# A change to a kernel

A Trainium2 kernel in raw Bass. Each change is traced through the code before it is run; then its result is given, and at the end why.

## The inputs

From the reference program:

~~~python
D_MODEL = 1024
BATCH = 1
SEQ = 512
DEPTH = 1
DEC_BATCH = 8
DEC_SEQ = 4
PAST_LEN = 2048
PAGE_SIZE = 128
SSM_WIDTH = D_MODEL // 2
SSM_GROUP = 16
SSM_GROUPS = SSM_WIDTH // SSM_GROUP
SSM_STATE = 64
NSA_HEADS = 8
HEAD_DIM = 64
NSA_WIDTH = NSA_HEADS * HEAD_DIM
NSA_KV = 2
NSA_REP = NSA_HEADS // NSA_KV
KV_WIDTH = NSA_KV * HEAD_DIM
BLK = 64
N_SEL = 16
WINDOW = 512
Q_CHUNK = 64
ROT_DIM = HEAD_DIM // 4
ROPE_THETA = 500000.0
MEM_LEN = 256
X_HEADS = 4
X_HEAD_DIM = 128
X_WIDTH = X_HEADS * X_HEAD_DIM
D_FF = 4 * D_MODEL
N_IN = SSM_WIDTH + NSA_WIDTH + 6 * KV_WIDTH + 3 * NSA_HEADS + 2 * D_MODEL
EPS = 1e-6
NEG_INF = -1e30
FORCE_SCORE = 1e4
F32 = jnp.float32
kernel_name = 'hybrid_s5_nsa_decode_step'
~~~

The reference program's inputs, by name, type and shape:

~~~text
x_prompt: float32 [1, 512, 1024]
x_sample: float32 [8, 4, 1024]
cache_nsa_kv: float32 [1, 160, 128, 4, 2, 64]
cache_win_kv: float32 [1, 8, 512, 2, 2, 64]
state_ssm: float32 [1, 8, 32, 64, 2]
cache_mem_kv: float32 [1, 8, 256, 2, 4, 128]
page_table: int32 [8, 16]
mem_prompt: float32 [1, 256, 1024]
g_mix_pre: float32 [1, 1024]
w_in: float32 [1, 1024, 3864]
ssm_lam_re: float32 [1, 32, 64]
ssm_lam_im: float32 [1, 32, 64]
ssm_log_dt: float32 [1, 32]
ssm_b_re: float32 [1, 32, 64, 16]
ssm_b_im: float32 [1, 32, 64, 16]
ssm_c_re: float32 [1, 32, 16, 64]
ssm_c_im: float32 [1, 32, 16, 64]
ssm_d: float32 [1, 512]
w_glu: float32 [1, 512, 512]
b_glu: float32 [1, 512]
cmp_pe_k: float32 [1, 64, 64]
w_cmpk1: float32 [1, 4096, 64]
w_cmpk2: float32 [1, 64, 64]
cmp_pe_v: float32 [1, 64, 64]
w_cmpv1: float32 [1, 4096, 64]
w_cmpv2: float32 [1, 64, 64]
w_br_ssm: float32 [1, 512, 1024]
w_br_nsa: float32 [1, 512, 1024]
w_out: float32 [1, 1024, 1024]
g_mix_post: float32 [1, 1024]
g_x_pre: float32 [1, 1024]
g_mem: float32 [1, 1024]
w_xq: float32 [1, 1024, 512]
w_xk: float32 [1, 1024, 512]
w_xv: float32 [1, 1024, 512]
w_xo: float32 [1, 512, 1024]
g_x_post: float32 [1, 1024]
g_mlp_pre: float32 [1, 1024]
w_up: float32 [1, 1024, 4096]
w_down: float32 [1, 4096, 1024]
g_mlp_post: float32 [1, 1024]
~~~

## The kernel

This version passes the check below. Parts that the changes do not touch are left out, as marked.

~~~python
import math
from contextlib import ExitStack
import numpy as np
import concourse.bass as bass
from concourse import mybir
F32 = mybir.dt.float32
F32R = mybir.dt.float32r
I32 = mybir.dt.int32
ALU = mybir.AluOpType
ACT = mybir.ActivationFunctionType
AX = mybir.AxisListType
P = 128
D = 1024
KD = D // P
TP, DB, DQ = 512, 8, 4
TS = DB * DQ
TOK = TP + TS
HALF = TOK // 2
NT = 5
# ... lines 20 to 23 left out
GP = G_SSM // 2
L = 8
NCH = TP // L
UROWS = NCH + 2 * DB
YROWS = NCH + DB
# ... lines 29 to 31 left out
WIN = 512
WT = WIN // P
# ... lines 34 to 44 left out
for _name, _n in (("ident", P), ("cos", NT * 8), ("sin", NT * 8), ("causal", P), ("cadd", 4 * 8), ("cmul", 4 * 8),
                  ("newadd", NG2 * TS), ("winadd", DQ), ("rows4", P), ("spread", NG2 * P), ("hmask", NH),
# ... lines 47 to 49 left out
CW = _w
def constants():
    c = np.zeros((P, CW), np.float32)
# ... lines 53 to 57 left out
    put("ident", np.eye(P))
# ... lines 59 to 61 left out
    pos[:, 4] = PAST + p % DQ
# ... lines 63 to 74 left out
    new = np.full((P, NG2, DB, DQ), NEG)
    for gg in range(NG2):
        for j in range(DQ):
# ... lines 78 to 80 left out
    put("winadd", np.where(np.arange(DQ)[None, :] > i[:, None], 0.0, NEG))
    put("rows4", (p[:, None] // 4) == (p[None, :] // 4))
    sp = np.zeros((TS, NG2, P))
    for gg in range(NG2):
        sp[(gg * 4 + b) * DQ + i, gg, p] = 1.0
# ... lines 86 to 90 left out
def hybrid_decoder_layer(nc, A, O):
    (y_prompt, y_sample, kv_prompt, kv_sample, win_prompt, win_sample, ssm_prompt, ssm_sample, mem_kv_prompt) = O
# ... lines 93 to 96 left out
    with ctx:
        sems = {}
        def sem(name):
            if name not in sems:
                sems[name] = ctx.enter_context(nc.semaphore(name))
            return sems[name]
# ... lines 103 to 108 left out
        page_ids = ctx.enter_context(nc.sbuf_tensor("page_ids", [1, DB * PAGES], I32))
# ... lines 110 to 119 left out
        consts = place(CW)
# ... lines 121 to 133 left out
        vc = place(DB * P).rearrange("p (b c) -> p b c", b=DB)
# ... lines 135 to 141 left out
        def C(name):
            o, n = _C[name]
            return consts[:, o:o + n]
        ident = C("ident")
# ... lines 146 to 150 left out
        psum = ctx.enter_context(nc.psum_tensor("banks", [P, 8, 512], F32))
        def bank(b, cols=512, at=0, rows=P):
            return psum[0:rows, b, at:at + cols]
        x_a = place(NT * D, R + 13312).rearrange("p (t c) -> p t c", t=NT)
# ... lines 155 to 158 left out
        eps = sm(1)
        ssq = sm(16)
        rms = sm(16)
# ... lines 162 to 178 left out
        c_in = place(512, R + 7680).rearrange("p (z g c) -> p z g c", z=2, g=GP)
# ... lines 180 to 195 left out
        h0raw = sm(256)
        hfp = sm(2 * GP).rearrange("p (z g) -> p z g", z=2)
        hfs = sm(2 * DB * GP).rearrange("p (z b g) -> p z b g", z=2, b=DB)
# ... lines 199 to 215 left out
        def cmp_arrived(cu):
            return sum(n * PAGES // 2 for c, (_, _, n) in enumerate(cmp_units[:cu + 1]) if c % 2 == cu % 2)
# ... lines 218 to 243 left out
        s_sel = place(PAST + TS, R + 5176)
        s_win = place(WIN + TS, R + 7256)
# ... lines 246 to 249 left out
        qbd = place(256, R + 25920).rearrange("p (b c) -> p b c", b=DB)
# ... lines 251 to 274 left out
        qz = place(DB * XH * 32, att0 + 7168).rearrange("p (b h c) -> p b h c", b=DB, h=XH)
# ... lines 276 to 348 left out
        index = {name: i for i, (name, _) in enumerate(chunks)}
        arrived, _n = [], [0] * RING
        for i, (_, parts) in enumerate(chunks):
# ... lines 352 to 397 left out
        def sample_head(h):
            b0 = pair_bank(("SO", 0))
            return psum[:, b0:b0 + 2, h * P:(h + 1) * P].rearrange("p s (j r) -> p s j r", r=32)[:, :, :, h * DQ:(h + 1) * DQ]
# ... lines 401 to 403 left out
        n_out = [0]
        STEPS = 4 * 4 * 4
        DN0 = index[("down", 0)] - SP0
        def h_tiles(t):
            p = (t % 16 * 2 + 4) % 32
            return hid0[:, p:p + 2, :]
        def store(eng, dst, src):
            eng.dma_start(dst, src).then_inc(outs_done, 16)
            n_out[0] += 16
        CMP1_AT = [7 + 8 * cu for cu in range(CU)]
        CMP2_AT = [at + 3 for at in CMP1_AT]
        assert CMP2_AT[-1] < 64
# ... lines 416 to 425 stand in the diff
            "scalar":
                "dt_ready sines pc_exp spT_out",
            "gpsimd":
                "x_zeroed mhalf_set eps_set zrow_set U_zeroed w1_zeroed qbd_zeroed qz_zeroed",
        }
        step_of = {n: (f"{e}_steps_done", i + 1) for e, names in once.items() for i, n in enumerate(names.split())}
        signalled = {}
        def step(name):
            return sem(step_of[name][0]), step_of[name][1]
        def signal(ins, name, n=1):
            if name in step_of:
                s, at = step_of[name]
                assert signalled.get(s, 0) == at - 1, (name, signalled)
                signalled[s] = at
                ins.then_inc(sem(s), 1)
            else:
                ins.then_inc(sem(name), n)
# ... lines 443 to 451 left out
        def tile_rows(t):
            return P if t < 4 else TS
# ... lines 454 to 458 left out
        def cmp_pages(eng, cu, half):
# ... lines 460 to 465 left out
            with eng.Fori(0, n * PAGES // 16) as n8:
                pages = page_numbers(eng, n8 * 8 + (s0 * PAGES + at))
                for i, page in enumerate(pages):
                    eng.dma_start(ck[cu][:, bass.ds(n8 * 8 + (at + i), 1), :],
                                  A["cache_nsa_kv"][0][bass.ds(page, 1), :, v].rearrange("n p g d -> p n (g d)"))\
                        .then_inc(sem(f"cmp_pages_{cu % 2}_{half}"), 16)
# ... lines 472 to 480 left out
                        eng.dma_start(kv_pg[:, b, kc * 4 + i:kc * 4 + i + 1, :],
                                      A["cache_nsa_kv"][0][bass.ds(page, 1), :, 2:4].rearrange("n p z g d -> p n (z g d)"))\
                            .then_inc(sem(f"kv_in_{kc}"), 16)
        block = ctx.enter_context(nc.Block())
        @block.sync
        def _(sp):
            nxt = [0]
            def weights(n=1):
                for _ in range(n):
                    i = nxt[0]
                    nxt[0] += 1
                    if i >= RING:
# ... lines 493 to 508 stand in the diff
            sp.dma_start(lamrow[0:GP, 2, 0:2], A["ssm_log_dt"][0].rearrange("(g m) -> g m", m=2))\
                .then_inc(sem("lam_in"), 16)
            for z, n in enumerate(("ssm_b_re", "ssm_b_im")):
                v = A[n][0].rearrange("(g m) s c -> m s g c", m=2)
                for m in range(2):
                    sp.dma_start(b_in[m * 64:m * 64 + 64, z], v[m]).then_inc(sem("bc_in"), 16)
            for z, n in enumerate(("ssm_c_re", "ssm_c_im")):
                v = A[n][0].rearrange("(a g m) c s -> a g c m s", a=2, m=2)
                for a in range(2):
                    for g in range(8):
                        sp.dma_start(c_raw[g * 16:g * 16 + 16, z, a, :].rearrange("c (m s) -> c m s", m=2), v[a, g])\
                            .then_inc(sem("bc_in"), 16)
            sp.dma_start(drow[:, :], A["ssm_d"][0].partition_broadcast(P)).then_inc(sem("bc_in"), 16)
            sp.dma_start(h0raw[:, :], A["state_ssm"][0].rearrange("b (g m) s z -> (b g) (m s z)", m=2))\
# ... lines 523 to 528 left out
            weights(9)
            store_gate(6)
            store_gate(7)
            weights(1)
            store_gate(8)
            store_gate(9)
            weights(1)
            store_gate(10)
            store_gate(11)
            weights(1)
            sp.wait_ge(sem("pages_in"), 16)
            cache = A["cache_nsa_kv"][0]
            for cu in range(CU):
# ... lines 542 to 552 left out
                if cu == 1:
                    weights(1)
                if cu % 3 == 0:
                    pe = A[("cmp_pe_k", "cmp_pe_v")[cu // 3]][0]
                    for h in range(2):
                        for g in range(2):
                            sp.dma_start(ck[cu][h * 64:h * 64 + 64, NP0 + 4, g * 64:g * 64 + 64], pe)\
                                .then_inc(sem("pe_in"), 16)
                if cu == 0:
                    for v2, name in enumerate(("w_cmpk2", "w_cmpv2")):
                        for h in range(2):
                            sp.dma_start(w2[h * 64:h * 64 + 64, v2, :], A[name][0]).then_inc(sem("w2_in"), 16)
            win = A["cache_win_kv"][0]
            for gg in range(NG2):
# ... lines 567 to 577 stand in the diff
            sp.wait_ge(sem("nsa_s_out"), NG2)
            for j in range(2):
                sp.wait_ge(sem(f"gates_out_{j}"), 16 * 3)
            for m in EARLY:
                sp.dma_start(g0_tiles[m] if m < 8 else g1[:, m - 8], gate_dram[(m - 6) * P:(m - 5) * P, :])\
                    .then_inc(sem("gates_in"), 16)
            sp.dma_start(gP[:, :], A["g_mix_post"][0].partition_broadcast(P)).then_inc(sem("gP_in"), 16)
            sp.dma_start(gX[:, :], A["g_x_pre"][0].partition_broadcast(P)).then_inc(sem("gX_in"), 16)
            weights(index[("outA", 3)] - nxt[0])
            def keys(b):
                if b >= 3:
                    sp.wait_ge(sem("kxs_T"), b - 2)
                sp.dma_start(kslots[b % 3], A["cache_mem_kv"][0, b, :, 0].rearrange("(t p) h d -> p t (h d)", p=P))\
# ... lines 591 to 594 left out
            sp.dma_start(x[0:TS, 4, :], A["x_sample"].rearrange("b q c -> (b q) c")).then_inc(sem("x2_in"), 16)
            for b in range(3):
                keys(b)
            weights(index[("xoA", 1)] - nxt[0])
            for b in range(3, 5):
                keys(b)
            weights(2)
            for b in range(5, DB):
                keys(b)
            sp.wait_ge(sem("late_mm"), late_at[("SS", 1)] + 1)
            for b in range(DB):
                if b == 4:
                    sp.wait_ge(sem("kxs_T"), DB)
# ... lines 608 to 612 left out
            sp.dma_start(gX[:, :], A["g_mlp_pre"][0].partition_broadcast(P)).then_inc(sem("gX_in"), 16)
            weights(index[("down", 6)] - nxt[0])
            sp.wait_ge(sem("late_mm"), len(late))
            sp.dma_start(gb2[:, :], A["g_mlp_post"][0].partition_broadcast(P)).then_inc(sem("gb2_in"), 16)
            weights(len(chunks) - nxt[0])
            sp.wait_ge(sem("y_done"), NT)
            sp.dma_start(y_prompt[0].rearrange("(t p) c -> p t c", p=P), x[:, 0:4, :]).then_inc(sem("y_stored"), 16)
            sp.dma_start(y_sample.rearrange("b q c -> (b q) c"), x[0:TS, 4, :]).then_inc(sem("y_stored"), 16)
            sp.wait_ge(sem("y_stored"), 32)
        @block.gpsimd
        def _(pool):
            signal(pool.memset(x_a[:, 4, :], 0.0), "x_zeroed")
            signal(pool.memset(mhalf, -0.5), "mhalf_set")
# ... lines 626 to 639 stand in the diff
                             (win_prompt[0, 0].rearrange("(t p) z g d -> p t (z g d)", p=P), kvt[:, 0:4, 512:768])):
                pool.dma_start(dst, src).then_inc(sem("kv_stored"), 16)
            for_b = win_sample[0].rearrange("b n z g d -> b n (z g d)")
            pool.dma_start(for_b[:, WIN - DQ:WIN, :], kvt[0:TS, 4, 512:768]).then_inc(sem("kv_stored"), 16)
            pool.wait_ge(*step("q_read"))
            signal(pool.memset(U[64:UROWS], 0.0), "U_zeroed")
            pool.wait_ge(*step("U_zeroed"))
            pool.wait_ge(sem("us_out"), 32)
            us_s = us_dram[TP:TOK].rearrange("(b q) c -> b q c", q=DQ)
            pool.dma_start(U[0:NCH], us_dram[0:TP].rearrange("(n j) c -> n j c", j=L)).then_inc(sem("U_in"), 16)
            pool.dma_start(U[NCH:NCH + DB, 0:DQ], us_s).then_inc(sem("U_in"), 16)
            pool.dma_start(U[NCH + DB:UROWS, DQ:L], us_s).then_inc(sem("U_in"), 16)
# ... lines 652 to 657 left out
            store(pool, ssm_prompt[0, 0].rearrange("(g m) s z -> g (m s z)", m=2), hout[0:GP, 0:256])
            store(pool, ssm_sample[0].rearrange("b (g m) s z -> (b g) (m s z)", m=2), hout[:, 256:512])
# ... lines 660 to 672 left out
            def inverse_rms(n):
                for _ in range(n):
                    e = rms_n[0]
                    rms_n[0] += 1
                    n_rows = TS if squares[e][1] == 4 else P
# ... lines 678 to 698 left out
        def _(pe):
# ... lines 700 to 713 left out
            def chunk(name, k, n):
                i = index[name]
                pe.wait_ge(w_sem[i % RING], arrived[i])
                return slot(i, k, n)
            def prenorm_T(tag, tiles, b0=4):
                for t in tiles:
                    pe.wait_ge(sem("tokens_normed"), normed[tag] + t + 1)
                    if t >= 2:
                        pe.wait_ge(sem("xT_out"), normed[tag] + t - 1)
                    n = tile_rows(t) if tag != "mem" else P
                    src = memn if tag != "mix" else xn
                    for k in range(KD):
# ... lines 726 to 732 stand in the diff
            pe.wait_ge(*step("gains_ready"))
            pe.wait_ge(sem("xT_out"), NT)
            def back(m):
                M = 24 if m == 14 else P
                pe.wait_ge(sem("lin_out"), done_unit(("in", m)))
                if m >= 2:
                    pe.wait_ge(sem("tok_ready"), m - 1)
                f = fT[:, m % 2]
                for t in range(NT):
                    n = tile_rows(t)
                    ins = pe.transpose(bank(4 + 2 * (m % 2) + t // 4, M, (t % 4) * P, rows=n),
                                       f[0:M, tok0(t):tok0(t) + n], ident[0:M, 0:M])
                signal(ins, "back_T")
            def gates(ms):
                for m in ms:
                    c = chunk(("gate", m // 2), KD, 256)
                    linear(("gate", m), lambda k: c[:, k, (m % 2) * P:(m % 2) * P + P], actT, KD)
            for m in range(15):
                c = chunk(("in", m // 2), KD, 256 if m < 14 else 24)
                if m == 14:
# ... lines 753 to 777 stand in the diff
            for n in range(8):
                if n == 0:
                    pe.wait_ge(*step("bp_ready"))
                if n >= 2:
                    pe.wait_ge(sem("m1_out"), n - 1)
                for i in range(4):
                    q = n * 4 + i
                    ins = pe.transpose(bank(4 + n % 2, P, i * P), BP[:, q // GP, q % GP], ident)
                signal(ins, "m1_T")
            for g in range(GP):
                for z in range(2):
                    ins = mm(bank(6, 32, g * 32), BP[:, z, g], cblk[:, z, g], start=(z == 0), stop=(z == 1))
            signal(ins, "lags_mm")
            pe.wait_ge(*step("roped"))
# ... lines 792 to 794 left out
            for i, s in enumerate(srcs):
                if i >= 2:
                    pe.wait_ge(sem("qk_out"), i - 1)
                for t in range(4):
                    pe.transpose(bank(4 + i % 2, P, t * P), s[:, t, :], ident)
                ins = pe.transpose(bank(7, TS, i * TS), s[0:TS, 4, :], ident[0:TS, 0:TS])
# ... lines 801 to 805 left out
            for n in range(6):
                if n >= 2:
                    pe.wait_ge(sem("ut_out"), n - 1)
                for g in range(n * 6, min(n * 6 + 6, G_SSM)):
                    ins = pe.transpose(bank(6 + n % 2, UROWS, (g - n * 6) * UROWS),
                                       U2[g // 16][0:UROWS, g % 16, :], ident[0:UROWS, 0:UROWS])
# ... lines 812 to 819 left out
            signal(ins, "z_mm")
# ... lines 821 to 837 left out
            for z in range(2):
                pe.transpose(bank(4, P, z * P, rows=GP), hfp[:, z], ident)
                ins = pe.transpose(bank(4, P, 256 + z * P), hfs[:, z], ident)
            signal(ins, "hfin_T")
            pe.wait_ge(sem("y_out"), 8)
            pe.wait_ge(*step("ssm_states"))
            for n in range(8):
# ... lines 845 to 847 left out
                for j in range(4):
                    i = half * 4 + j
                    ins = pe.transpose(bank(4 + n % 2, YROWS, j * YROWS), y_sb[0:YROWS, L - 1 - i, ct * P:(ct + 1) * P],
                                       ident[0:YROWS, 0:YROWS])
# ... lines 852 to 856 left out
            def cmp1(cu):
                (v, s0, ns), first = cmp_units[cu], cu % 3 == 0
                pe.wait_ge(sem("w1_in"), 64 * (v + 1))
                for half in range(2):
                    pe.wait_ge(sem(f"cmp_pages_{cu % 2}_{half}"), 16 * cmp_arrived(cu))
# ... lines 862 to 894 left out
            for i in range(N + 3):
# ... lines 896 to 902 left out
                if 2 <= i < N + 2:
# ... lines 904 to 908 left out
                    for kt in range(qt + 1):
                        ins = pe.transpose(bank(2 + j % 2, P, kt * P), p_sb[:, j % 2, kt * P:(kt + 1) * P], ident)
# ... lines 911 to 933 left out
            signal(ins, "sc_done")
            pe.wait_ge(*step("pc_ready"))
            for n in range(8):
                if n >= 2:
                    pe.wait_ge(sem("pcT_out"), n - 1)
                for i in range(4):
                    h = n * 4 + i
                    ins = pe.transpose(bank(2 + n % 2, P, i * P, rows=8), pc_s[:, h * 8:h * 8 + 8], ident)
# ... lines 942 to 949 left out
            for qt in range(4):
# ... lines 951 to 953 left out
                for r in range(REP):
                    ins = pe.transpose(bank(6 + qt % 2, P, r * P), o_acc[:, qt, r * P:(r + 1) * P], ident)
                signal(ins, "o_T")
            pe.wait_ge(sem("nsa_out"), 4)
            for gg in range(NG2):
                if gg:
                    pe.wait_ge(sem("nsa_s_out"), gg)
                signal(mm(bank(6, 24), C("spread")[0:TS, gg * P:(gg + 1) * P], gtk[0:TS, 4, :], start=True, stop=True),
# ... lines 962 to 969 left out
                for u in range(5 + 1):
                    if u < 5:
                        kc = KC_ORDER[u]
                        for b in range(4):
# ... lines 974 to 980 left out
                            for i in range(4):
                                ins = pe.transpose(bank(KT_BANKS[b], P, i * P), kv_pg[:, b, kc % 4 * 4 + i, 0:P], ident)
# ... lines 983 to 1000 left out
                signal(pe.transpose(bank(7, P, 64, rows=32), pcs, ident), "pcs_T")
                for n in range(6):
# ... lines 1003 to 1010 left out
                    if n < 4:
                        for i in range(4):
                            ins = pe.transpose(bank(b_, P, i * P), s_sel[:, (n * 4 + i) * P:(n * 4 + i + 1) * P], ident)
                    elif n == 4:
                        pe.transpose(bank(b_, P, 0, rows=TS), s_sel[:, PAST:PAST + TS], ident)
                        ins = pe.transpose(bank(b_, P, P, rows=TS), s_win[:, WIN:WIN + TS], ident)
                    else:
                        for i in range(4):
                            ins = pe.transpose(bank(b_, P, i * P), s_win[:, i * P:(i + 1) * P], ident)
# ... lines 1020 to 1027 left out
                for b in range(4):
                    pv(b, pT_sel[0:TS, 16], kvt[0:TS, 4, 384:512])
                for b in range(4):
                    pv(b, pT_win[0:TS, 4], kvt[0:TS, 4, 640:768])
# ... lines 1032 to 1040 left out
                signal(pe.transpose(bank(7, P, 384), so_sb, ident), "so_T")
# ... lines 1042 to 1057 left out
            for h in range(XH):
                for t in range(2):
                    ins = pe.transpose(bank(6 + h // 2, P, (h % 2) * 256 + t * P), kx[:, t, h * P:(h + 1) * P], ident)
# ... lines 1061 to 1120 left out
            def post_T(i, t):
# ... lines 1122 to 1127 left out
                for k in range(KD):
                    ins = pe.transpose(bank(b + k // 4, P, (k % 4) * P, rows=n), yT[:, k, tok0(t):tok0(t) + n], ident)
                signal(ins, "post_T")
            def pre_T(t):
# ... lines 1132 to 1137 left out
                for k in range(KD):
                    ins = pe.transpose(bank(2 + k // 4, n, (k % 4) * P), nrm[0:n, q % 2, k * P:(k + 1) * P], ident[0:n, 0:n])
                signal(ins, "pre_T")
            def keys_T(b):
                pe.wait_ge(sem(f"k_win_{b % 3}"), 16 * NG2 + 16 * (b // 3 + 1))
                b0 = pair(("K", b), sem("kxsT_out"), b + 1)
                for h in range(XH):
                    for m in range(2):
                        ins = pe.transpose(bank(b0 + h // 2, P, (h % 2) * 256 + m * P), kslots[b % 3][:, m, h * P:(h + 1) * P], ident)
# ... lines 1147 to 1159 left out
                b0 = pair(("S", t), sem("px_exp"), 4 * i + 4)
# ... lines 1161 to 1164 left out
            def probs_T(t):
# ... lines 1166 to 1168 left out
                for h in range(XH):
                    for m in range(2):
                        ins = pe.transpose(bank(2 + h // 2, P, (h % 2) * 256 + m * P), px[:, i % 2, h, m * P:(m + 1) * P], ident)
# ... lines 1172 to 1235 left out
            for i in range(4):
                ins = pe.transpose(bank(b0, P, i * P), ss[:, i // 2, (i % 2) * P:(i % 2) * P + P], ident)
# ... lines 1238 to 1249 left out
            for i in range(8):
                ins = pe.transpose(bank(b0 + i // 4, P, (i % 4) * P), o_s[:, i // 4, (i % 4) * P:(i % 4) * P + P], ident)
# ... lines 1252 to 1301 left out
                                         stop=(t % 16 == 15 and i == 1 and z == 2))
                signal(ins, "down_mm")
            pe.wait_ge(sem("down_out"), 16)
            for t in range(NT):
                if t >= 2:
                    pe.wait_ge(sem("y_done"), t - 1)
                n = tile_rows(t)
                for k in range(KD):
                    ins = pe.transpose(bank(4 + 2 * (t % 2) + k // 4, P, (k % 4) * P, rows=n), y2T[:, k, tok0(t):tok0(t) + n], ident)
                signal(ins, "y2_T")
        @block.scalar
        def _(act):
# ... lines 1314 to 1319 stand in the diff
                own.wait()
                signal(fn(rms[:, t:t + 1], ssq[:, t:t + 1], ACT.Sqrt, bias=eps, scale=1.0 / D), "rms_mix")
            lr = lamrow
            act.wait_ge(sem("lam_in"), 48)
            signal(fn(lr[0:GP, 2, 0:2], lr[0:GP, 2, 0:2], ACT.Exp), "dt_ready")
            def take(name, f, M=P):
                u = unit[name]
                act.wait_ge(sem("lin_done"), u + 1)
                for h in range(2):
                    signal(f(h, bank(2 * (u % 2) + h, HALF, rows=M), slice(h * HALF, (h + 1) * HALF)), "lin_out")
            for m in range(15):
                if m == 1:
                    act.wait_ge(*step("half_angles"))
                    own(fn(lr[0:GP, 10, :], lr[0:GP, 8, :], ACT.Sin))
                    signal(fn(lr[0:GP, 11, :], lr[0:GP, 9, :], ACT.Sin), "sines")
                if m >= 2:
                    act.wait_ge(sem("back_T"), m - 1)
                if m < 14:
                    take(("in", m), lambda h, ps, s: fn(fT[:, m % 2, s], ps, ACT.Copy))
                else:
                    take(("in", m), lambda h, ps, s: fn(fT[0:24, m % 2, s], ps, ACT.Sigmoid), 24)
            def early_gate(m):
                if m - 6 >= 2:
                    act.wait_ge(sem(f"gates_out_{m % 2}"), 16 * ((m - 6) // 2))
                take(("gate", m), lambda h, ps, s: fn(stage[m % 2][:, s], ps, ACT.Sigmoid))
# ... lines 1345 to 1348 left out
            for a in range(2):
                signal(fn(U2[a][0:UROWS].rearrange("p g (j c) -> p g j c", c=C_SSM),
# ... lines 1351 to 1353 left out
            for n in range(8):
# ... lines 1355 to 1359 left out
                if half == 0:
                    own(fn(yg[:, ct, TP:TOK].rearrange("p (b i) -> p i b", i=DQ), ps[:, :, NCH:YROWS], ACT.Gelu_apprx_tanh))
                signal(fn(yg[:, ct, 0:TP].rearrange("p (n i) -> p i n", i=L)[:, half * 4:half * 4 + 4, :],
                          ps[:, :, 0:NCH], ACT.Gelu_apprx_tanh), "yT_out")
            for m in range(4):
                take(("glu", m), lambda h, ps, s: fn(sg[:, m, s], ps, ACT.Sigmoid, bias=bglu[:, m:m + 1]))
            def cmp_gelu(cu):
                (v, s0, ns), first = cmp_units[cu], cu % 3 == 0
                act.wait_ge(sem("cmp_done"), cu + 1)
                if first:
                    own(fn(cbias[:, v:v + 1], bank(6, 1, 2 * (NP0 + 4)), ACT.Copy))
# ... lines 1371 to 1374 left out
                for h in range(2):
                    rows = slice(h * 64, h * 64 + 64)
                    ins = fn(hz[rows, cu % 2, :, 0:n, h].rearrange("p g n -> p n g"),
# ... lines 1378 to 1383 left out
            for i in range(64):
# ... lines 1385 to 1389 left out
                signal(fn(p_sb[:, i % 2, 0:n], bank(S_BANKS[i % 3], n), ACT.Exp, bias=nmx[:, i:i + 1],
# ... lines 1391 to 1394 left out
            signal(fn(pc_e, pc_s, ACT.Exp), "pc_exp")
            for gg in range(NG2):
                act.wait_ge(sem("pcs_max"), gg + 1)
                signal(fn(pcs, bank(7, 32), ACT.Exp, bias=sst[:, 0:1], accum_out=sst[:, 1:2]), "pcs_exp")
                for u in range(20):
# ... lines 1400 to 1402 left out
                    signal(fn(keys_page(b, kc), bank(KT_BANKS[b]).rearrange("p (n k) -> p n k", n=4), ACT.Copy), "kt_out")
                act.wait_ge(sem("sel_max"), gg + 1)
                signal(fn(s_sel, s_sel, ACT.Exp, bias=sst[:, 2:3], accum_out=sst[:, 3:4]), "sel_exp")
                signal(fn(s_win, s_win, ACT.Exp, bias=sst[:, 4:5], accum_out=sst[:, 5:6]), "sel_exp")
# ... lines 1407 to 1410 left out
                for m in (range(5) if gg == 0 else (5,)):
                    take(("gate", m), lambda h, ps, s: fn(g0_tiles[m][:, s], ps, ACT.Sigmoid))
            squares_n = [0]
            def square(kind, t, src, junk_, *wait):
# ... lines 1415 to 1421 left out
                signal(fn(junk_[0:n], src, ACT.Square, accum_out=sq2[0:n, e:e + 1]), "squares")
            for m in range(12, 16):
# ... lines 1424 to 1426 left out
                take(("gate", m), lambda h, ps, s: fn(dst[:, s], ps, ACT.Sigmoid))
# ... lines 1428 to 1430 left out
            def split_hi(n):
# ... lines 1432 to 1435 left out
                signal(fn(w_hi[:, n % 2], ring[:, i % RING, :], ACT.Copy), "w_hi")
            act.wait_ge(sem("mem_stored"), 32)
            for m in range(KD):
                act.wait_ge(sem("merged"), m + 1)
                signal(fn(A_hi[:, m, :], g0_tiles[m], ACT.Copy), "a_hi")
            split_hi(0)
            split_hi(1)
            def y_take(i, half, m):
# ... lines 1444 to 1446 left out
                signal(fn(yT[:, m, toks], bank(late_at[name] % 2, N), ACT.Copy), "proj_out")
            def q_take(half, m):
# ... lines 1449 to 1451 left out
                signal(fn(qxT[:, m, toks], bank(v % 2, N), ACT.Copy, scale=XD ** -0.5), "q_out")
# ... lines 1453 to 1459 left out
            def pre_hi(i, t):
                n = tile_rows(t)
                act.wait_ge(sem("pre_T"), NT * i + TILES.index(t) + 1)
                signal(fn(A_hi[:, :, tok0(t):tok0(t) + n],
                          psum[:, 2:4, :].rearrange("p b (k t) -> p (b k) t", k=4)[:, :, 0:n], ACT.Copy), "c_hi")
            def keys_take(b):
# ... lines 1466 to 1469 left out
                signal(fn(kxsT[b].rearrange("p h m -> p (h m)"), psum[:, b0:b0 + 2, :].rearrange("p b c -> p (b c)"),
                          ACT.Copy), "kxsT_out")
            def scores_take(s_):
                v = late_at[("SS", s_)]
                act.wait_ge(sem("late_mm"), v + 1)
                signal(fn(ss[:, s_, :], bank(v % 2, 256), ACT.Copy), "ss_out")
            def exp(t):
# ... lines 1477 to 1480 left out
                for h in range(XH):
                    signal(fn(px[:, i % 2, h, :], bank(b0 + h // 2, 256, (h % 2) * 256), ACT.Exp,
                              bias=xst[:, i * 8 + h:i * 8 + h + 1], accum_out=xst[:, i * 8 + 4 + h:i * 8 + 5 + h]), "px_exp")
            def heads_hi(t):
                v = late_at[("OT", t)]
                act.wait_ge(sem("late_mm"), v + 1)
                signal(fn(A_hi[:, 0:XH, tok0(t):tok0(t) + P], bank(v % 2).rearrange("p (h t) -> p h t", h=XH), ACT.Copy), "oT_hi")
# ... lines 1488 to 1544 left out
            for s_ in range(2):
                signal(fn(ss[:, s_, :], ss[:, s_, :], ACT.Exp, bias=sst2[:, s_:s_ + 1], accum_out=sst2[:, 2 + s_:3 + s_]), "sp_exp")
# ... lines 1547 to 1549 left out
            signal(fn(pTs.rearrange("p s q -> p (s q)"), bank(v % 2), ACT.Copy), "spT_out")
            for s_ in range(2):
                v = late_at[("SPV", s_)]
                act.wait_ge(sem("late_mm"), v + 1)
                signal(fn(o_s[:, s_, :], bank(v % 2), ACT.Copy), "so2_out")
            act.wait_ge(*step("so2_T"))
            for h in range(XH):
                signal(fn(A_hi[:, h, TP:TOK].rearrange("p (s j q) -> p s j q", s=2, q=DQ), sample_head(h), ACT.Copy), "oT_hi")
# ... lines 1558 to 1581 left out
            def up_take(half, m):
# ... lines 1583 to 1585 left out
                signal(fn(hid(m)[:, toks], bank(v % 2, N), ACT.Relu), "up_out")
# ... lines 1587 to 1605 left out
            for t in range(STEPS + 2):
                if t < STEPS:
# ... lines 1608 to 1611 left out
                    signal(fn(h_split[:, t % 3, 0], h_tiles(t), ACT.Copy), "h_hi")
# ... lines 1613 to 1615 left out
                if t % 16 == 1 and t > 1:
                    m = t // 16 - 1
                    act.wait_ge(sem("down_mm"), 16 * (m + 1))
                    for j in range(2):
                        for h in range(2):
                            signal(fn(y2T[:, 2 * m + j, h * HALF:(h + 1) * HALF], bank(4 * (m % 2) + 2 * j + h, HALF), ACT.Copy),
# ... lines 1622 to 1627 left out
        def _(dve):
# ... lines 1629 to 1649 left out
            def prenorm(tag, src, ntiles, dst, j0, tmp, b0=4, before=None):
# ... lines 1651 to 1664 left out
                for t in range(ntiles):
# ... lines 1666 to 1670 left out
                    link(dve.reciprocal(rstd[0:n, r], rms[0:n, r]))
# ... lines 1672 to 1676 left out
            dve.wait_ge(*step("vecs_T"))
            signal(cp(pv, bank(0, 36)), "gains_ready")
            dve.wait_ge(*step("gains_ready"))
            prenorm("mix", x_a, NT, actT, 0, xn)
            lr = lambda i: lamrow[0:GP, i, :]
            def setup():
# ... lines 1683 to 1690 left out
                link(ts(k, k, -ROUND, None, ALU.add))
                c1 = 6.28125
                c2 = float(np.float32(TWO_PI - c1) .view(np.uint32) & 0xFFFFF000 and
                           np.array([np.float32(TWO_PI - c1).view(np.uint32) & 0xFFFFF000], np.uint32).view(np.float32)[0])
                c3 = TWO_PI - c1 - c2
                for i, c in enumerate((c1, c2, c3)):
                    link(stt(r, k, -c, th if i == 0 else r, ALU.mult, ALU.add))
                link(ts(lr(8), r, 0.5, math.pi / 2, ALU.mult, ALU.min))
                link(ts(lr(8), lr(8), -math.pi / 2, None, ALU.max))
                link(ts(lr(9), lr(8), -1.0, None, ALU.mult))
                link(tt(lr(9), lr(9), lr(8), ALU.max))
                signal(ts(lr(9), lr(9), -1.0, math.pi / 2, ALU.mult, ALU.add), "half_angles")
# ... lines 1703 to 1713 stand in the diff
                sh, ch, cm1, sn = lr(10), lr(11), lr(14), lr(15)
                link(tt(cm1, sh, sh, ALU.mult))
                link(tt(sn, sh, ch, ALU.mult))
                link(ts(cm1, cm1, -2.0, None, ALU.mult))
                link(ts(sn, sn, 2.0, None, ALU.mult))
                link(ts(w, m, 1.0, None, ALU.add))
# ... lines 1720 to 1725 stand in the diff
                link(tt(lr(18), lr(18), lr(19), ALU.add))
                link(dve.reciprocal(lr(18), lr(18)))
                link(tt(lr(5), lr(17), lre, ALU.mult))
                link(tt(lr(6), lr(16), lim, ALU.mult))
                link(tt(lr(7), lr(16), lre, ALU.mult))
                link(tt(lr(8), lr(17), lim, ALU.mult))
                link(tt(lr(5), lr(5), lr(6), ALU.add))
                link(tt(lr(7), lr(7), lr(8), ALU.subtract))
                link(tt(lr(2), lr(5), lr(18), ALU.mult))
                link(tt(lr(3), lr(7), lr(18), ALU.mult))
                link(ts(lr(0), lr(17), 1.0, None, ALU.add))
                link(cp(lr(1), lr(16)))
                link(ts(lr(4), cm1, 1.0, None, ALU.add))
                link(cp(lr(5), sn))
                link(tt(lr(6), w, w, ALU.mult))
                own.wait()
# ... lines 1742 to 1760 stand in the diff
                    link(cp(pw[:, z, 1, :], lam_s[:, z, :]))
                own.wait()
                pt = pwt.rearrange("p (z n g) -> p z n g", z=2, n=4)
                for n in (1, 2, 4):
                    cmul([pw[:, z, n + 1:2 * n + 1, :] for z in range(2)],
# ... lines 1766 to 1782 stand in the diff
                    link(cp(cblk[s, 0, :, m, :], c_in[s, 0]))
                    link(ts(cblk[s, 1, :, m, :], c_in[s, 1], -1.0, None, ALU.mult))
                own.wait()
                mark("bp_ready")
                yield
                for i in range(L):
                    cmul([M2[:, z, :, i, :] for z in range(2)], pwb(L - i), [c_in[:, z] for z in range(2)], mt)
                    own.wait()
                    if i % 3 == 2:
                        yield
                link(ts(M2[:, 1].rearrange("p g j c -> p (g j c)"), M2[:, 1].rearrange("p g j c -> p (g j c)"), -1.0, None,
                        ALU.mult))
                while True:
                    yield
# ... lines 1797 to 1802 left out
                if m < 14:
                    return kvt[:, :, (m - 8) * P:(m - 7) * P]
                return gtk
            for m in range(15):
                dve.wait_ge(sem("back_T"), m + 1)
                M = 24 if m == 14 else P
                scale = HD ** -0.5 if 4 <= m < 8 else 1.0
                dst = token_tile(m)
                b = 4 + 2 * (m % 2)
                own(ts(dst[0:TS, 4, :], bank(b + 1, M, 0, rows=TS), scale, None, ALU.mult))
                signal(ts(dst[:, 0:4, :], bank(b, 4 * P).rearrange("p (t c) -> p t c", t=4)[:, :, 0:M], scale, None,
                          ALU.mult), "tok_ready")
# ... lines 1815 to 1820 stand in the diff
                      for n in ("cos", "sin")]
                h4 = tile[rows, t0:t1, :].rearrange("p t (h d) -> p t h d", d=HD)
                x1, x2 = h4[:, :, :, 0:8], h4[:, :, :, 8:16]
                tmp = [rope_t[rows, z, 0:nt * heads * 8].rearrange("p (t h f) -> p t h f", t=nt, h=heads) for z in range(2)]
                own(tt(tmp[0], x2, cs[1], ALU.mult))
                own(tt(tmp[1], x1, cs[1], ALU.mult))
                own.wait()
                own(tt(x1, x1, cs[0], ALU.mult))
                own(tt(x2, x2, cs[0], ALU.mult))
                own.wait()
                own(tt(x1, x1, tmp[0], ALU.subtract))
                return tt(x2, x2, tmp[1], ALU.add)
            for kind in (0, 2, 4):
                for t0, t1, rows in ((0, 4, slice(0, P)), (4, 5, slice(0, TS))):
# ... lines 1835 to 1838 left out
            signal(ins, "roped")
            for t0, t1, rows in ((0, 4, slice(0, P)), (4, 5, slice(0, TS))):
                dve.wait_ge(*step("roped"))
# ... lines 1842 to 1853 left out
            dve.wait_ge(*step("lags_mm"))
# ... lines 1855 to 1859 left out
            own(cp(qT[:, :, TP:TOK], bank(7, 4 * TS).rearrange("p (r t) -> p r t", r=4)))
            signal(cp(kT[:, :, TP:TOK], bank(7, 2 * TS, 4 * TS).rearrange("p (b t) -> p b t", b=2)), "qk_out")
# ... lines 1862 to 1891 left out
            dve.wait_ge(*step("z_mm"))
# ... lines 1893 to 1910 left out
            h0v = [h0raw[:, z * P:(z + 1) * P].rearrange("p (b g) -> p b g", b=DB) for z in range(2)]
# ... lines 1912 to 1916 left out
            cmul([hfs[:, z] for z in range(2)], [bc(pw[:, z, 4:5, :], [P, DB, GP]) for z in range(2)], h0v,
                 [rt[:, z * 8:z * 8 + 2, :].rearrange("p a n -> p (a n)").rearrange("p (b g) -> p b g", b=DB) for z in range(2)])
# ... lines 1919 to 1928 left out
            dve.wait_ge(*step("hfin_T"))
# ... lines 1930 to 1998 left out
            dve.wait_ge(*step("sc_done"))
# ... lines 2000 to 2030 left out
            for g in range(2):
                s = slice(g * 64, g * 64 + 64)
                for r in range(REP):
                    own(cp(qbd[s].rearrange("p b (g q r) -> p b g q r", g=2, q=DQ)[:, :, g, :, r],
                           qT[s, r, TP:TOK].rearrange("p (b q) -> p b q", q=DQ)))
            own.wait()
            mark("qbd_ready")
            for gg in range(NG2):
# ... lines 2039 to 2062 left out
                for u, kc in enumerate(KC_ORDER):
# ... lines 2064 to 2069 left out
                    else:
                        own(tt(s_win[:, 0:DQ], ps[:, 0:DQ], C("winadd"), ALU.add))
                        signal(cp(s_win[:, DQ:WIN], ps[:, DQ:WIN]), "s_out")
                dve.wait_ge(sem("snew_mm"), gg + 1)
                na = C("newadd")[:, gg * TS:(gg + 1) * TS]
                own(tt(s_sel[:, PAST:PAST + TS], bank(6, TS, 128), na, ALU.add))
                own(tt(s_win[:, WIN:WIN + TS], bank(6, TS, 160), na, ALU.add))
# ... lines 2077 to 2090 left out
                for n in range(6):
# ... lines 2092 to 2095 left out
                    elif n == 4:
                        own(cp(pT_sel[0:TS, 16, :], bank(b_, P, 0, rows=TS)))
                        signal(cp(pT_win[0:TS, 4, :], bank(b_, P, P, rows=TS)), "ps_out")
# ... lines 2099 to 2103 left out
                for g in range(2):
                    s = slice(g * 64, g * 64 + 64)
                    src = psum[s, 7, 384:512].rearrange("p (b g q r) -> p g r b q", b=4, g=2, q=DQ)[:, g]
                    dst = nsaT[s, :, TP + gg * 16:TP + gg * 16 + 16].rearrange("p r (b q) -> p r b q", q=DQ)
# ... lines 2108 to 2220 left out
            for h in range(XH):
                ins = cp(qz[:, :, h, h * DQ:(h + 1) * DQ], qxT[:, h, TP:TOK].rearrange("p (b q) -> p b q", q=DQ))
# ... lines 2223 to 2249 left out
            for h in range(XH):
                signal(tt(A_lo[:, h, TP:TOK].rearrange("p (s j q) -> p s j q", s=2, q=DQ), sample_head(h),
                          A_hi[:, h, TP:TOK].bitcast(F32).rearrange("p (s j q) -> p s j q", s=2, q=DQ), ALU.subtract), "oT_lo")
# ... lines 2253 to 2304 left out
_INS = ["x_prompt", "x_sample", "cache_nsa_kv", "cache_win_kv", "state_ssm", "cache_mem_kv", "page_table", "mem_prompt",
# ... lines 2306 to 2309 left out
_OUTS = [(1, TP, D), (DB, DQ, D), (1, 1, TP, 4, NKV, HD), (1, DB, DQ, 4, NKV, HD), (1, 1, WIN, 2, NKV, HD),
         (1, DB, WIN, 2, NKV, HD), (1, 1, G_SSM, S_SSM, 2), (1, DB, G_SSM, S_SSM, 2), (1, 1, MEM, 2, XH, XD)]
def kernel(**inputs):
# ... lines 2313 to 2315 left out
    arrays, A = {}, {}
    for name in _INS + ["consts"]:
        a = np.ascontiguousarray(constants() if name == "consts" else inputs[name])
        arrays[f"in_{name}"] = a
        A[name] = nc.dram_tensor(f"in_{name}", a.shape, mybir.dt.from_np(a.dtype), kind="ExternalInput").ap()
# ... lines 2321 to 2324 left out
~~~

## The check

Each version is built for the chip and then run in the instruction-level simulator with its race detector on. The run must end, and the outputs must be finite and agree with the reference within bounds. A version can fail by a data race, a semaphore race, a deadlock, NaN or inf, wrong values, a read of memory that it has not written, or a refusal by the build. The simulator fills memory that was never written with NaN and refuses most reads of bytes that still belong to an earlier tile.

## Change 1, to the kernel above

~~~diff
--- before.py
+++ after.py
@@ -416,10 +416,10 @@
         S_BANKS = (0, 1, 7)
         once = {
             "tensor":
-                "vecs_T lam_T c_T h0_T lags_mm z_mm hfin_T sc_done "
+                "vecs_T lam_T h0_T c_T lags_mm z_mm hfin_T sc_done "
                 "kx_T so2_T",
             "vector":
-                "gains_ready half_angles lam_ready lam_out c_out h0_out bp_ready roped "
+                "gains_ready half_angles lam_ready lam_out h0_out c_out bp_ready roped "
                 "q_roped lags_ready q_read z_out h_ready hfin_ready ssm_states ssm_read "
                 "pc_shifted pc_ready prompt_attn_done qbd_ready qz_ready sp_max "
                 "sp_ready",
@@ -493,16 +493,20 @@
                         sp.wait_ge(*freed(i - RING))
                     for dst, src in chunks[i][1]:
                         sp.dma_start(dst, src).then_inc(w_sem[i % RING], 16)
-            sp.dma_start(consts[:, :], A["consts"]).then_inc(sem("consts_in"), 16)
-            sp.wait_ge(*step("x_zeroed"))
-            for t in range(4):
+            def x_load(t):
                 sp.dma_start(x_a[:, t, :], A["x_prompt"][0, t * P:(t + 1) * P, :]).then_inc(sem(f"x_in_{t}"), 16)
-            sp.dma_start(x_a[0:TS, 4, :], A["x_sample"].rearrange("b q c -> (b q) c")).then_inc(sem("x_in_4"), 16)
+            x_load(0)
+            sp.dma_start(ident, A["consts"][:, 0:P]).then_inc(sem("ident_in"), 16)
             for i, n in enumerate(("g_mix_pre", "g_x_pre", "g_mlp_pre", "g_mem")):
                 sp.dma_start(vecs[i * 8:i * 8 + 8, :], A[n][0].rearrange("(k p) -> k p", p=P))\
                     .then_inc(sem("vecs_in"), 16)
             sp.dma_start(vecs[32:36, :], A["b_glu"][0].rearrange("(k p) -> k p", p=P)).then_inc(sem("vecs_in"), 16)
+            for t in range(1, 4):
+                x_load(t)
+            sp.wait_ge(*step("x_zeroed"))
+            sp.dma_start(x_a[0:TS, 4, :], A["x_sample"].rearrange("b q c -> (b q) c")).then_inc(sem("x_in_4"), 16)
             weights(2)
+            sp.dma_start(consts[:, P:CW], A["consts"][:, P:CW]).then_inc(sem("tables_in"), 16)
             for i, n in enumerate(("ssm_lam_re", "ssm_lam_im")):
                 sp.dma_start(lamrow[0:GP, i, :], A[n][0].rearrange("(g m) s -> g (m s)", m=2))\
                     .then_inc(sem("lam_in"), 16)
@@ -567,11 +571,14 @@
                 sel_pages(sp, gg, 0)
                 if gg == 0:
                     sp.wait_ge(*step("prompt_attn_done"))
+                else:
+                    weights(1)
                 for b in range(4):
                     w = win[gg * 4 + b].rearrange("(n p) z g d -> z p n (g d)", p=P)
                     sp.wait_ge(sem("s_mm"), gg * 20 + b + 1)
                     sp.dma_start(kv_pg[:, b, 0:WT, 0:P], w[0]).then_inc(sem(f"k_win_{b}"), 16)
                     sp.dma_start(v_win[:, b], w[1]).then_inc(sem("v_win_in"), 16)
+            weights(1)
             sp.wait_ge(sem("sample_pv"), 4 * NG2)
             for t in range(2):
                 sp.dma_start(memx[:, t, :], A["mem_prompt"][0, t * P:(t + 1) * P, :]).then_inc(sem("mem_in"), 16)
@@ -626,14 +633,14 @@
             signal(pool.memset(eps, EPS), "eps_set")
             pool.memset(hz, 0.0)
             signal(pool.memset(zrow[0:112, :], 0.0), "zrow_set")
-            for b in range(DB):
-                store(pool, win_sample[0, b, 0:WIN - DQ], A["cache_win_kv"][0, b, DQ:WIN])
             pool.wait_ge(*step("zrow_set"))
             pool.dma_start(gk_dram[P:P + 112, :], zrow[0:112, :]).then_inc(sem("gk_out"), 16)
             pool.wait_ge(sem("tok_ready"), 4)
             pool.dma_start(us_dram[0:TP].rearrange("(t p) c -> p t c", p=P), u_tok[:, 0:4, :])\
                 .then_inc(sem("us_out"), 16)
             pool.dma_start(us_dram[TP:TOK], u_tok[0:TS, 4, :]).then_inc(sem("us_out"), 16)
+            for b in range(DB):
+                store(pool, win_sample[0, b, 0:WIN - DQ], A["cache_win_kv"][0, b, DQ:WIN])
             pool.wait_ge(*step("roped"))
             for dst, src in ((kv_prompt[0, 0].rearrange("(t p) z g d -> p t (z g d)", p=P), kvt[:, 0:4, 0:512]),
                              (kv_sample[0].rearrange("b q z g d -> (b q) (z g d)"), kvt[0:TS, 4, 0:512]),
@@ -726,7 +733,7 @@
                         ins = pe.transpose(bank(b0 + 2 * (t % 2) + k // 4, n, (k % 4) * P), src[0:n, t % 2, k * P:(k + 1) * P],
                                            ident[0:n, 0:n])
                     signal(ins, "tokens_T")
-            pe.wait_ge(sem("consts_in"), 16)
+            pe.wait_ge(sem("ident_in"), 16)
             pe.wait_ge(sem("vecs_in"), 80)
             signal(pe.transpose(bank(0, 36), vecs[0:36, :], ident[0:36, 0:36]), "vecs_T")
             prenorm_T("mix", range(NT))
@@ -753,25 +760,28 @@
                     linear(("in", m), lambda k: c[:, k, 0:24], actT, KD, 24)
                 else:
                     linear(("in", m), lambda k: c[:, k, (m % 2) * P:(m % 2) * P + P], actT, KD)
+                if m == 6:
+                    pe.wait_ge(*step("h0_out"))
+                if m == 8:
+                    pe.wait_ge(*step("c_out"))
                 if m >= 1:
                     back(m - 1)
-                if m == 2:
+                if m == 5:
                     pe.wait_ge(*step("lam_ready"))
-                    pe.wait_ge(sem("tok_ready"), 2)
+                    pe.wait_ge(sem("tok_ready"), 4)
                     for v in range(7):
                         ins = pe.transpose(bank(7, GP, 256 + v * GP), lamrow[0:GP, v, :], ident[0:GP, 0:GP])
                     signal(ins, "lam_T")
-                    pe.wait_ge(*step("lam_out"))
                     pe.wait_ge(sem("bc_in"), BC_IN)
+                    for z in range(2):
+                        ins = pe.transpose(bank(7, P, z * P), h0raw.rearrange("p (s z) -> p z s", z=2)[:, z], ident)
+                    signal(ins, "h0_T")
+                if m == 7:
+                    pe.wait_ge(sem("tok_ready"), 6)
                     for z in range(2):
                         for a in range(2):
                             ins = pe.transpose(bank(7, P, (z * 2 + a) * P), c_raw[:, z, a, :], ident)
                     signal(ins, "c_T")
-                    pe.wait_ge(*step("c_out"))
-                    for z in range(2):
-                        ins = pe.transpose(bank(7, P, z * P), h0raw.rearrange("p (s z) -> p z s", z=2)[:, z], ident)
-                    signal(ins, "h0_T")
-                    pe.wait_ge(*step("h0_out"))
             back(14)
             gates((6,))
             pe.wait_ge(sem("tok_ready"), 15)
@@ -1314,6 +1324,7 @@
             own = Own(act, "act_steps")
             fn = act.activation
             act.wait_ge(*step("eps_set"))
+            own(fn(rms[:, 15:16], eps, ACT.Sqrt))
             for t in range(NT):
                 act.wait_ge(sem(f"x_in_{t}"), 16)
                 own(fn(junk, x_a[:, t, :], ACT.Square, accum_out=ssq[:, t:t + 1]))
@@ -1703,11 +1714,14 @@
                 link(ts(a, a, -60.0, 1.0 / 64, ALU.max, ALU.mult))
                 m, w = lr(12), lr(13)
                 link(ts(m, a, 1.0 / 8, 1.0, ALU.mult, ALU.add))
+                yield
                 for n in (7, 6, 5, 4, 3, 2):
                     link(tt(m, m, a, ALU.mult))
                     link(ts(m, m, 1.0 / n, 1.0, ALU.mult, ALU.add))
                 link(tt(m, m, a, ALU.mult))
-                for _ in range(6):
+                for i in range(6):
+                    if i == 2:
+                        yield
                     link(ts(w, m, 2.0, None, ALU.add))
                     link(tt(m, m, w, ALU.mult))
                 dve.wait_ge(*step("sines"))
@@ -1720,6 +1734,7 @@
                 link(tt(lr(5), m, cm1, ALU.mult))
                 link(tt(lr(16), w, sn, ALU.mult))
                 link(tt(lr(17), m, cm1, ALU.add))
+                yield
                 link(tt(lr(18), lre, lre, ALU.mult))
                 link(tt(lr(19), lim, lim, ALU.mult))
                 link(tt(lr(17), lr(17), lr(5), ALU.add))
@@ -1742,19 +1757,15 @@
                 link(tt(lr(6), lr(6), lr(6), ALU.mult))
                 signal(tt(lr(6), lr(6), lr(6), ALU.mult), "lam_ready")
                 yield
-                dve.wait_ge(*step("lam_T"))
+                dve.wait_ge(*step("h0_T"))
                 signal(cp(lam_s.rearrange("p v g -> p (v g)"), bank(7, 7 * GP, 256)), "lam_out")
-                dve.wait_ge(*step("c_T"))
-                signal(cp(c_in.rearrange("p z g c -> p (z g c)"), bank(7)), "c_out")
-                dve.wait_ge(*step("lam_out"))
-                dve.wait_ge(*step("c_out"))
-                dve.wait_ge(*step("h0_T"))
                 for z in range(2):
                     ins = cp(h0raw[:, z * P:(z + 1) * P], bank(7, P, z * P))
                     if z == 0:
                         link(ins)
                 signal(ins, "h0_out")
                 yield
+                dve.wait_ge(*step("lam_out"))
                 link(dve.memset(pw[:, 0, 0, :], 1.0))
                 link(dve.memset(pw[:, 1, 0, :], 0.0))
                 for z in range(2):
@@ -1766,17 +1777,23 @@
                          [bc(pw[:, z, n:n + 1, :], [P, n, GP]) for z in range(2)],
                          [pw[:, z, 1:n + 1, :] for z in range(2)], [pt[:, z, 0:n, :] for z in range(2)])
                     own.wait()
+                yield
+                dve.wait_ge(*step("c_T"))
+                signal(cp(c_in.rearrange("p z g c -> p (z g c)"), bank(7)), "c_out")
                 dve.wait_ge(sem("bc_in"), BC_IN)
                 wv = [bc(lam_s[:, 2 + z, :].unsqueeze(2), [P, GP, C_SSM]) for z in range(2)]
                 mt = [mtmp[:, z] for z in range(2)]
                 cmul([bb[:, z] for z in range(2)], wv, [b_in[:, z] for z in range(2)], mt)
                 own.wait()
+                yield
                 pwb = lambda n: [bc(pw[:, z, n, :].unsqueeze(2), [P, GP, C_SSM]) for z in range(2)]
                 for j in range(L):
                     cmul([BP[:, z, :, j, :] for z in range(2)], pwb(L - 1 - j), [bb[:, z] for z in range(2)], mt)
                     if j == 3:
                         yield
                 own.wait()
+                yield
+                dve.wait_ge(*step("c_out"))
                 link(dve.memset(cblk.rearrange("p z g m c -> p (z g m c)"), 0.0))
                 for m in range(2):
                     s = slice(m * 64, m * 64 + 64)
@@ -1815,6 +1832,7 @@
                 if m <= 12:
                     next(steps)
             dve.wait_ge(sem("tok_ready"), 15)
+            dve.wait_ge(sem("tables_in"), 16)
             def rope(t0, t1, rows, tile, heads):
                 nt = t1 - t0
                 cs = [bc(C(n)[rows].rearrange("p (t f) -> p t f", t=NT)[:, t0:t1, :].unsqueeze(2), [rows.stop, nt, heads, 8])
~~~

### Trace

1. The hunks in order.
- `once`: `h0_T` before `c_T`, `h0_out` before `c_out`; shared step semaphores.
- SP start: `x_load(0)` first; `consts_in` split into `ident_in` (columns 0:P) and `tables_in` (P:CW); `x_zeroed` wait moved before `x_in_4` only.
- SP gg loop: two added `weights(1)`; ring slots, `freed`.
- Pool: the `win_sample` stores move after the `us_dram` stores.
- PE: waits `ident_in`.
- PE "in" loop: bank 7 users move to m=5 (`lam_T`, `h0_T`) and m=7 (`c_T`); waits `h0_out` at m=6, `c_out` at m=8; PE's `lam_out` wait removed.
- ACT: extra Sqrt into `rms[:, 15:16]`.
- DVE `setup`: five more yields; bank 7 copies reordered.
- DVE: `tables_in` wait before rope.

2. Signal order against the assert. PE signals `lam_T`, `h0_T`, `c_T`; DVE signals `lam_out`, `h0_out`, `c_out`, `bp_ready`. Both match the new lists, so `signalled.get(s, 0) == at - 1` holds. Tensor values: `h0_T`=3, `c_T`=4.

3. Input loads. The memset covers `x_a[:, 4, :]` alone, and the DMA into tile 4 still follows `sp.wait_ge(*step("x_zeroed"))`. "ident" is the first constant with P columns, so `consts[:, 0:P]` is `ident` and the two DMAs are disjoint. `vecs_in` still totals 5×16 = 80.

4. Who reads the other constants before `tables_in`? The first printed reader is rope (`cos`, `sin`) on DVE, directly behind the new wait. PE reads `C("spread")` after waits on `roped` and later DVE steps, which follow that wait. `mhalf` and `eps` are memset by Pool under their own names. Readers in omitted lines cannot be traced.

5. Segments of `setup`. `next(steps)` runs for DVE m=0..12, 13 calls, after `tok_ready` = m+1 is issued. The old yields: `lam_ready`, `h0_out`, j==3, `bp_ready`, M2 at i=2 and i=5, the final loop. New numbering: call 0 half angles; 1 up to the first `m`; 2 to i==2; 3 `sines` through `lr(17)`; 4 `lam_ready`; 5 `lam_out`/`h0_out`; 6 powers; 7 `c_out` and `bb`; 8 BP j≤3; 9 BP rest; 10 `cblk`, `bp_ready`; 11 M2 i≤2; 12 M2 i≤5.

6. Recount of step 5: the added yields are three before `lam_ready` (after `m`, i==2, after `lr(17)`) and three after (after powers, after `bb`, after BP), six in all, not five as step 1 said. The numbering of step 5 already holds all six. With it, call 12 stops at the yield of i=5; M2 for i=6, 7 and the sign flip of `M2[:, 1]` need a fourteenth call.

7. Does the count agree with the PE constants? PE waits `lam_ready` at m=5 after `back(4)`; DVE call 4 follows `back_T` ≥ 5, which `back(4)` gives. DVE call 5 waits `h0_T` (PE m=5) but is reached only after `back_T` ≥ 6, which is `back(5)` in PE m=6. PE m=6 waits `h0_out` before `back(5)`. With the numbering of step 5 this is a cycle, so the exact call index decides the outcome and needs the printed lines.

8. The old code fixes the index. Old PE at m=2: `back(1)` gives `back_T` = 2, then `lam_ready`, `lam_out`, `c_out`, `h0_out` are all waited on inside m=2, before `back(2)`. DVE can therefore only be at m ≤ 1: the `lam_ready` segment and the `h0_out` segment both ran by the call at m=1. With a yield between them, and one call per m, `lam_ready` was at call m=0 and `h0_out` at call m=1. The half-angle segment ran in the same call or in a priming call before the loop (lines 1797 to 1802 are left out). This corrects step 5: every index drops by one.

9. Corrected schedule: m=0 up to first `m`; m=1 to i==2; m=2 `sines` (ACT m=1, needing only `half_angles`); m=3 `lam_ready`; m=4 `lam_out`, `h0_out`; m=5 powers; m=6 `c_out`, `bb`; m=7, 8 BP; m=9 `bp_ready`; m=10, 11 M2 to i=5; m=12 M2 i=6, 7 and the sign flip. The 13 calls end exactly on the final yield, which resolves the shortfall of step 6.

10. Deadlock trace. PE m=5: `back(4)` needs `tok_ready` ≥ 3; `lam_ready` comes from DVE m=3 (`back_T` ≥ 4, given). DVE m=4 has `back_T` = 5, waits `h0_T`, given in PE m=5 after `bc_in`. PE m=6 gets `h0_out`. PE m=7: `back(6)` gives `back_T` = 7, `tok_ready` ≥ 6 comes from DVE m=5, `c_T` is signalled, DVE m=6 gives `c_out`, PE m=8 proceeds. No cycle forms.

11. Bank 7. `back(m)` uses banks 4/5 for even m and 6/7 for odd m (t=4 lands in 7). `back(3)` writes bank 7, DVE m=3 reads it with `own(ts(...bank(b + 1...)))` ahead of the `tok_ready` = 4 instruction; PE waits `tok_ready` ≥ 4 before `lam_T`. `lam_T` fills columns 256..256+7·16 = 368, `h0_T` columns 0..256: disjoint, and transposes accumulate nothing. The removed `lam_out` wait is harmless because DVE now reads bank 7 only after `h0_T`, when PE is done there; DVE m=4's own tile reads use banks 4 and 5. `back(5)` writes bank 7 after `h0_out`, whose value 5 on the shared vector semaphore needs `lam_out` counted too. The z=0 copy is linked and earlier on the same FIFO queue. `c_T` follows `tok_ready` ≥ 6, the read of `back(5)`. `back(7)` follows `c_out`.

12. SBUF orders. `h0raw` is overwritten by DVE after `h0_T`, its PE reader. `lam_s` is read after `dve.wait_ge(*step("lam_out"))`. `c_in` is read after the `c_out` wait; it is now written at m=6, after the powers finished under `own.wait()`. Whether `c_in` at R+7680 overlaps another live buffer is in omitted lines; its write only moves later.

13. ACT warm-up. `eps` is read after `eps_set`; column 15 of the 16-wide `rms` is outside t=0..4, and the first `own.wait()` in the loop covers it. `own` counts it itself. √1e-6 is finite.

14. The two `weights(1)`. `nxt` advances, and `weights(index[("outA", 3)] - nxt[0])` absorbs them. Could `freed(i - RING)` block SP ahead of the gg=1 window loads? The first call comes after `prompt_attn_done` and gg=0's loads; ACT takes gates 0..4 during gg=0, so chunks are consumed then. `RING`, `freed` and the chunk order are left out, so this is not traceable further.

15. Pool stores write `win_sample[0, b, 0:WIN - DQ]`, disjoint from rows `WIN - DQ:WIN`; `n_out` is unchanged.

16. The printed lines give no fault once the call index is fixed by the old schedule. The riskiest new access is the bank 7 write by `back(5)` over the `lam_T`/`h0_T` data, closed by `pe.wait_ge(*step("h0_out"))` at m=6. The residual doubt is the ring wait of step 14. The forecast is a pass.

Verdict before the run: it passes the check (chance of passing: 75 in 100).

### Result

The version passed the check. It also gave the right result on a Trainium2 chip.

## Why change 1 passed

A near version failed with a data race:

~~~text
PsumBankConflict: PSUM bank conflict (core 0): DVE READ(banks) and the earlier PE WRITE(banks) both use PSUM bank 7, partitions 0-31, and nothing orders them: the earlier instruction is PE instruction #171 and engine DVE is only synchronized with PE instructions through #169.
Prior Instruction I-5817 :  PE Matmult out=[dt.float32@banks_set+3712:[[4096, 128], [1, 128]]] in=[dt.float32@arena_set:[[35932, 128], [1, 128]], dt.float32@arena_set+1862:[[35932, 128], [2, 128]]] start_tensor_calc=True stop_tensor_calc=True is_transpose=True tile_size=(128, 128) tile_position=(0, 0)  update:S[tensor_steps_done]++1
[cut]
~~~

From that version to this one:

~~~diff
--- before.py
+++ after.py
@@ -1758,7 +1758,6 @@
                 signal(tt(lr(6), lr(6), lr(6), ALU.mult), "lam_ready")
                 yield
-                dve.wait_ge(*step("lam_T"))
+                dve.wait_ge(*step("h0_T"))
                 signal(cp(lam_s.rearrange("p v g -> p (v g)"), bank(7, 7 * GP, 256)), "lam_out")
-                dve.wait_ge(*step("h0_T"))
                 for z in range(2):
                     ins = cp(h0raw[:, z * P:(z + 1) * P], bank(7, P, z * P))
~~~

The weakest place is PSUM bank 7 at PE's `m == 5`. The change removes `pe.wait_ge(*step("lam_out"))`, so after `lam_T` (columns 256 up to 256+7·16 = 368) PE goes on, behind only the `bc_in` wait, to the two `h0raw` transposes (columns 0 up to 256) in the same bank. Only `dve.wait_ge(*step("h0_T"))`, placed ahead of the `lam_s` copy, keeps DVE out of the bank until PE has finished.

The deciding rule is stated by the message and by the Trainium skill, "PSUM — Partial Sum Buffer": two engines on one bank and quadrant collide even at disjoint columns, with error status 1004 and wrong reads.

The near version waited only for `lam_T` before that copy. Its message shows DVE synchronized through PE #169 while PE #171 writes bank 7: a transpose with input step `[2, 128]` that updates `tensor_steps_done`. Offset 3712 = 7·512+128 matches z=1, the instruction signalling `h0_T`. The DVE read is cut from the message; #169 lies two instructions before #171, at the last `lam_T` transpose, and the `lam_out` copy is the only DVE instruction between the near version's waits on `lam_T` and `h0_T`.

In the earlier kernel DVE also waited only for `lam_T`, but PE's wait on `lam_out` held its next bank 7 writes back.

The trace in hindsight. Step 11 decided it: DVE reads bank 7 only after `h0_T`. Step 8 fixed the call index.

False steps:
- Step 1, "five more yields": six (corrected in step 6). Step 1 also puts both added `weights(1)` in the gg loop; the second stands after the loop.
- Step 5, "call 4 `lam_ready`; 5 `lam_out`/`h0_out`": m=3 and m=4 (corrected in steps 8 and 9); step 6's "fourteenth call" and step 7's cycle fall with it.

Step 16 is right that the `h0_out` wait orders `back(5)`, but it ranked that write as riskiest; the near version broke at the `lam_out` copy.

Steps 4, 8, 12 and 14 rested on left-out lines, and `GP` = 16 was taken from context. The pass settles the ring wait of step 14 and the call index.

To carry over. When a change drops a PE wait between two groups of writes into one PSUM bank and quadrant, and no other PE wait covers the reads between them, check that every other engine's read of those groups waits for the last PE write of the run, not only for the write of its own columns.
